# Resized the shared activation-tile pool and re-cut the feed-forward width slices in the decoder-layer kernel

A Trainium2 kernel in Tile, reviewed for correctness before it was run.

## The reference

~~~python
import jax, jax.numpy as jnp
from jax import lax
import numpy as np
D_MODEL = 2048
BATCH = 1
SEQ = 256
DEPTH = 1
EPS = 1e-6
A_HEADS = 16
A_KV_HEADS = 4
A_HEAD_DIM = 64
A_WIDTH = A_HEADS * A_HEAD_DIM
A_KV_WIDTH = A_KV_HEADS * A_HEAD_DIM
WINDOW = 128
BLOCK = 128
ROT_DIM = A_HEAD_DIM // 4
ROPE_THETA = 500000.0
B_HEADS = 8
B_KEY_DIM = 128
B_VAL_DIM = 128
B_KEY_WIDTH = B_HEADS * B_KEY_DIM
B_WIDTH = B_HEADS * B_VAL_DIM
CHUNK = 64
FF_DIM = 5632
PLE_DIM = 256
SPLITS = (A_WIDTH, A_KV_WIDTH, A_KV_WIDTH, B_KEY_WIDTH, B_KEY_WIDTH, B_WIDTH, B_WIDTH, D_MODEL, D_MODEL)
IN_DIM = A_WIDTH + 2 * A_KV_WIDTH + 2 * B_KEY_WIDTH + 2 * B_WIDTH + 2 * D_MODEL
kernel_name = "hybrid_swa_sink_hgrn2_macaron_ple"
def rmsnorm(x, w):
    x32 = x.astype(jnp.float32)
    y = x32 * lax.rsqrt(jnp.mean(x32 * x32, axis=-1, keepdims=True) + EPS)
    return (y * w.astype(jnp.float32)).astype(x.dtype)
def swiglu(h, w_gate, w_up, w_down):
    return (jax.nn.silu(h @ w_gate) * (h @ w_up)) @ w_down
def partial_rope(t, positions):
    t32 = t.astype(jnp.float32)
    rot, rest = t32[..., :ROT_DIM], t32[..., ROT_DIM:]
    inv_freq = jnp.power(jnp.float32(ROPE_THETA), -jnp.arange(0, ROT_DIM, 2, dtype=jnp.float32) / ROT_DIM)
    ang = positions.astype(jnp.float32)[..., None] * inv_freq
    cos, sin = jnp.cos(ang)[:, :, None, :], jnp.sin(ang)[:, :, None, :]
    x1, x2 = rot[..., :ROT_DIM // 2], rot[..., ROT_DIM // 2:]
    out = jnp.concatenate([x1 * cos - x2 * sin, x2 * cos + x1 * sin, rest], axis=-1)
    return out.astype(t.dtype)
def sliding_window_attention(q, k, v, sinks):
    b, s = q.shape[0], q.shape[1]
    nb = s // BLOCK
    g = A_HEADS // A_KV_HEADS
    qb = q.reshape(b, nb, BLOCK, A_KV_HEADS, g, A_HEAD_DIM)
    kb = k.reshape(b, nb, BLOCK, A_KV_HEADS, A_HEAD_DIM)
    vb = v.reshape(b, nb, BLOCK, A_KV_HEADS, A_HEAD_DIM)
    def with_prev(t):
        prev = jnp.pad(t[:, :-1], ((0, 0), (1, 0), (0, 0), (0, 0), (0, 0)))
        return jnp.concatenate([prev, t], axis=2)
    kk, vv = with_prev(kb), with_prev(vb)
    scale = A_HEAD_DIM ** -0.5
    scores = jnp.einsum('bnqhgd,bnkhd->bnhgqk', qb, kk).astype(jnp.float32) * scale
    qi = jnp.arange(BLOCK)[:, None]
    kj = jnp.arange(2 * BLOCK)[None, :]
    dist = qi + BLOCK - kj
    blk = jnp.arange(nb)[:, None, None]
    allowed = (dist >= 0) & (dist < WINDOW) & ((blk > 0) | (kj >= BLOCK))
    scores = jnp.where(allowed[None, :, None, None], scores, -jnp.inf)
    sink = sinks.astype(jnp.float32).reshape(A_KV_HEADS, g)[None, None, :, :, None, None]
    m = jnp.maximum(jnp.max(scores, axis=-1, keepdims=True), sink)
    e = jnp.exp(scores - m)
    denom = jnp.sum(e, axis=-1, keepdims=True) + jnp.exp(sink - m)
    probs = (e / denom).astype(v.dtype)
    o = jnp.einsum('bnhgqk,bnkhd->bnqhgd', probs, vv)
    return o.reshape(b, s, A_WIDTH)
def hgrn2_chunk_step(state, inp):
    q, k, v, log_f = inp
    cum = jnp.cumsum(log_f, axis=2)
    causal = jnp.tril(jnp.ones((CHUNK, CHUNK), dtype=bool))
    diff = cum[:, :, :, None, :] - cum[:, :, None, :, :]
    decay = jnp.exp(jnp.where(causal[None, None, :, :, None], diff, -jnp.inf))
    scores = jnp.einsum('bhtd,bhsd,bhtsd->bhts', q, k, decay)
    o = scores @ v + jnp.einsum('bhtd,bhde->bhte', q * jnp.exp(cum), state)
    last = cum[:, :, -1:, :]
    new_state = jnp.exp(last[:, :, 0, :])[..., None] * state + jnp.einsum('bhsd,bhse->bhde', k * jnp.exp(last - cum), v)
    return new_state, o
def hgrn2(q_pre, f_pre, i_in, lb):
    b, s = q_pre.shape[0], q_pre.shape[1]
    nc = s // CHUNK
    f32 = f_pre.astype(jnp.float32)
    q = jax.nn.silu(q_pre.astype(jnp.float32))
    log_f = jnp.logaddexp(jnp.log(lb), jnp.log1p(-lb) + jax.nn.log_sigmoid(f32))
    k = (1.0 - lb) * jax.nn.sigmoid(-f32)
    v = i_in.astype(jnp.float32)
    def to_chunks(t):
        return t.reshape(b, nc, CHUNK, B_HEADS, t.shape[-1]).transpose(1, 0, 3, 2, 4)
    state0 = jnp.zeros((b, B_HEADS, B_KEY_DIM, B_VAL_DIM), jnp.float32)
    _, o = lax.scan(hgrn2_chunk_step, state0, (to_chunks(q), to_chunks(k), to_chunks(v), to_chunks(log_f)))
    return o.transpose(1, 0, 3, 2, 4).reshape(b, s, B_HEADS, B_VAL_DIM)
def setup_inputs(seed: int = 0) -> dict:
    key = jax.random.key(seed)
    ks = jax.random.split(key, 24)
    def nrm(k, shape, fan_in):
        return jax.random.normal(k, shape, jnp.float32) * fan_in ** -0.5
    def gain(k, shape):
        return 1.0 + 0.02 * jax.random.normal(k, shape, jnp.float32)
    return {
        "x": jax.random.normal(ks[0], (BATCH, SEQ, D_MODEL), jnp.float32),
        "p": jax.random.normal(ks[1], (DEPTH, BATCH, SEQ, PLE_DIM), jnp.float32),
        "positions": jnp.broadcast_to(jnp.arange(SEQ, dtype=jnp.int32), (BATCH, SEQ)),
        "ffn1_norm": gain(ks[2], (DEPTH, D_MODEL)),
        "ffn1_w_gate": nrm(ks[3], (DEPTH, D_MODEL, FF_DIM), D_MODEL),
        "ffn1_w_up": nrm(ks[4], (DEPTH, D_MODEL, FF_DIM), D_MODEL),
        "ffn1_w_down": nrm(ks[5], (DEPTH, FF_DIM, D_MODEL), FF_DIM),
        "mix_norm": gain(ks[6], (DEPTH, D_MODEL)),
        "w_in": nrm(ks[7], (DEPTH, D_MODEL, IN_DIM), D_MODEL),
        "attn_sinks": 0.5 * jax.random.normal(ks[8], (DEPTH, A_HEADS), jnp.float32),
        "hgrn_lower_bound": 0.1 * jax.random.normal(ks[9], (DEPTH + 1, B_KEY_WIDTH), jnp.float32),
        "hgrn_norm": gain(ks[10], (DEPTH, B_WIDTH)),
        "w_up_a": nrm(ks[11], (DEPTH, A_WIDTH, D_MODEL), A_WIDTH),
        "w_up_b": nrm(ks[12], (DEPTH, B_WIDTH, D_MODEL), B_WIDTH),
        "w_out": nrm(ks[13], (DEPTH, D_MODEL, D_MODEL), D_MODEL),
        "ffn2_norm": gain(ks[14], (DEPTH, D_MODEL)),
        "ffn2_w_gate": nrm(ks[15], (DEPTH, D_MODEL, FF_DIM), D_MODEL),
        "ffn2_w_up": nrm(ks[16], (DEPTH, D_MODEL, FF_DIM), D_MODEL),
        "ffn2_w_down": nrm(ks[17], (DEPTH, FF_DIM, D_MODEL), FF_DIM),
        "ple_norm": gain(ks[18], (DEPTH, D_MODEL)),
        "ple_w_gate": nrm(ks[19], (DEPTH, D_MODEL, D_MODEL), D_MODEL),
        "ple_w_proj": nrm(ks[20], (DEPTH, PLE_DIM, D_MODEL), PLE_DIM),
        "final_norm": gain(ks[21], (D_MODEL,)),
    }
def reference(x, p, positions, ffn1_norm, ffn1_w_gate, ffn1_w_up, ffn1_w_down, mix_norm, w_in,
              attn_sinks, hgrn_lower_bound, hgrn_norm, w_up_a, w_up_b, w_out, ffn2_norm,
              ffn2_w_gate, ffn2_w_up, ffn2_w_down, ple_norm, ple_w_gate, ple_w_proj, final_norm):
    b, s = x.shape[0], x.shape[1]
    offsets = np.cumsum(SPLITS)[:-1].tolist()
    lb_all = jnp.cumsum(jax.nn.softmax(hgrn_lower_bound.astype(jnp.float32), axis=0), axis=0)
    for l in range(DEPTH):
        h = rmsnorm(x, ffn1_norm[l])
        x = x + 0.5 * swiglu(h, ffn1_w_gate[l], ffn1_w_up[l], ffn1_w_down[l])
        h = rmsnorm(x, mix_norm[l])
        proj = h @ w_in[l]
        q_a, k_a, v_a, q_b, f_b, i_b, og_b, gate_a, gate_b = jnp.split(proj, offsets, axis=-1)
        q_a = partial_rope(q_a.reshape(b, s, A_HEADS, A_HEAD_DIM), positions)
        k_a = partial_rope(k_a.reshape(b, s, A_KV_HEADS, A_HEAD_DIM), positions)
        v_a = v_a.reshape(b, s, A_KV_HEADS, A_HEAD_DIM)
        out_a = sliding_window_attention(q_a, k_a, v_a, attn_sinks[l])
        lb = lb_all[l].reshape(B_HEADS, B_KEY_DIM)
        o_b = hgrn2(q_b.reshape(b, s, B_HEADS, B_KEY_DIM), f_b.reshape(b, s, B_HEADS, B_KEY_DIM),
                    i_b.reshape(b, s, B_HEADS, B_VAL_DIM), lb)
        o_b = rmsnorm(o_b, hgrn_norm[l].reshape(B_HEADS, B_VAL_DIM)).astype(x.dtype)
        out_b = (o_b * jax.nn.silu(og_b.reshape(b, s, B_HEADS, B_VAL_DIM))).reshape(b, s, B_WIDTH)
        merged = jax.nn.sigmoid(gate_a) * (out_a @ w_up_a[l]) + jax.nn.sigmoid(gate_b) * (out_b @ w_up_b[l])
        x = x + merged @ w_out[l]
        h = rmsnorm(x, ffn2_norm[l])
        x = x + 0.5 * swiglu(h, ffn2_w_gate[l], ffn2_w_up[l], ffn2_w_down[l])
        g = jax.nn.sigmoid(rmsnorm(x, ple_norm[l]) @ ple_w_gate[l])
        x = x + g * (p[l].astype(x.dtype) @ ple_w_proj[l])
    return rmsnorm(x, final_norm)
_drawn_inputs = setup_inputs
def setup_inputs(seed=0):
    import zlib
    import numpy as np
    out = dict(_drawn_inputs(seed))
    spreads = {}
    factors = {'ffn1_norm': 6.663,
     'mix_norm': 6.206,
     'attn_sinks': 200.0,
     'hgrn_lower_bound': 8.0,
     'hgrn_norm': 24.31,
     'ffn2_norm': 25.191,
     'ple_norm': 200.0,
     'final_norm': 21.088,
     'p': 3.05,
     'ple_w_gate': 13.026,
     'ple_w_proj': 3.04}
    for name, (base, spread) in spreads.items():
        noise = np.random.default_rng([zlib.crc32(name.encode()), seed]).standard_normal(out[name].shape)
        drawn = base * np.exp(spread * noise) if base else spread * noise
        out[name] = __import__('jax').numpy.asarray(drawn.astype(out[name].dtype))
    for name, factor in factors.items():
        out[name] = (out[name] * factor).astype(out[name].dtype)
    return out
~~~

## The kernel before

This version passed the check below.

~~~python
import math
from contextlib import ExitStack
import numpy as np
import concourse.bass as bass
import concourse.tile as tile
from concourse import mybir
from concourse._compat import with_exitstack
F32 = mybir.dt.float32
F32R = mybir.dt.float32r
I32 = mybir.dt.int32
U8 = mybir.dt.uint8
AF = mybir.ActivationFunctionType
ALU = mybir.AluOpType
AX = mybir.AxisListType
P = 128
D = 2048
S = 256
KC = D // P
FF = 5632
EPS = 1e-6
LEVELS = (1, 2, 4, 8, 16, 32, 64)
AHEAD = 4
ACTS = 17
PRIO = 3000
class Weights:
    def __init__(self, tc, pool, order, aps):
        self.tc, self.nc, self.pool = tc, tc.nc, pool
        self.order, self.aps = order, aps
        self.done = 0
        self.used = 0
        self.ready = {}
        self.delayed = []
        self.queues = [[], []]
    def later(self, n, fn):
        self.delayed.append([n, fn])
    def pump(self):
        for d in self.delayed:
            d[0] -= 1
        due = [d for d in self.delayed if d[0] <= 0]
        self.delayed = [d for d in self.delayed if d[0] > 0]
        for _, fn in due:
            fn()
        for q, width in zip(self.queues, (1, 2)):
            for task in q[:width]:
                try:
                    next(task)
                except StopIteration:
                    q.remove(task)
    def drain(self):
        while self.delayed or any(self.queues):
            self.pump()
    def prep(self, parts=1):
        nc = self.nc
        i = self.done
        prio = PRIO if i > 12 else 0
        self.done += 1
        name, idx = self.order[i]
        src = self.aps[name]
        for j in idx:
            src = src[j]
        with self.tc.high_priority(offset=prio):
            raw = self.pool.tile([P, 1024], F32, tag="raw", name=f"raw{i}", bufs=6)
            hi = self.pool.tile([P, 1024], F32R, tag="whi", name=f"whi{i}", bufs=5)
            lo = self.pool.tile([P, 1024], F32R, tag="wlo", name=f"wlo{i}", bufs=5)
            n = 1024 // parts
            for p in range(parts):
                c = slice(p * n, (p + 1) * n)
                nc.sync.dma_start(raw[:, c], src[:, c])
                nc.scalar.copy(hi[:, c], raw[:, c])
                nc.vector.tensor_tensor(lo[:, c], raw[:, c], hi[:, c].bitcast(F32), op=ALU.subtract)
        self.ready[i] = (hi, lo)
    def next(self, key):
        i = self.used
        assert self.order[i] == key, (self.order[i], key)
        self.used += 1
        while self.done < min(i + 1 + AHEAD, len(self.order)):
            self.prep()
        self.pump()
        return self.ready.pop(i)
FF_SLICES = [(0, 6), (6, 11)]
MIX = (
    ("i", 0), ("fq", 0), ("fq", 1), ("og", 0), ("kv", 0), ("fq", 2),
    ("q", 0), ("fq", 3), ("q", 1), ("i", 1), ("og", 1),
)
GATES = ((0, 1), (), (2,), (3,))
def weight_order():
    order = []
    def add(name, *idx):
        order.append((name, tuple(idx)))
    def block(name, nb, kg1=8, kg0=0):
        for kg in range(kg0, kg1):
            add(name, kg, nb)
    def ffn(n):
        for a, b in FF_SLICES:
            for c in range(a, b):
                block(f"ffn{n}_gate", c)
                block(f"ffn{n}_up", c)
            for nb in range(4):
                block(f"ffn{n}_down", nb, 2 * b, 2 * a)
    ffn(1)
    for what, j in MIX:
        if what == "fq":
            for h in (2 * j, 2 * j + 1):
                for w in ("w_f", "w_q"):
                    for hh in range(2):
                        add(w, h, hh)
        else:
            block({"i": "w_i", "kv": "w_kv", "q": "w_qa", "og": "w_og"}[what], j)
    for nb in range(4):
        for g in GATES[nb]:
            block("w_ga", g)
            block("w_gb", g)
        block("w_ua", nb, 4)
        block("w_ub", nb, 4)
    for nb in range(4):
        block("w_out", nb)
    ffn(2)
    for nb in range(4):
        block("ple_proj", nb, 1)
        block("ple_gate", nb)
    return order
@with_exitstack
def decoder_layer(ctx: ExitStack, tc: tile.TileContext, io, out):
    nc = tc.nc
    const = ctx.enter_context(tc.tile_pool(name="const", bufs=1))
    sb = ctx.enter_context(tc.tile_pool(name="sb", bufs=1))
    psum = ctx.enter_context(tc.tile_pool(name="psum", bufs=1, space=bass.MemoryType.PSUM))
    def acc(name):
        return psum.tile([P, 512], F32, tag="acc", name=name, bufs=4)
    def misc(shape, name):
        return psum.tile(shape, F32, tag="misc", name=name, bufs=4)
    counter = [0]
    def uid(s):
        counter[0] += 1
        return f"{s}_{counter[0]}"
    def atile(shape=(P, 2, 2, S), dt=F32R, name="act"):
        return sb.tile(list(shape), dt, tag="act", name=uid(name), bufs=ACTS)
    def etile(shape=(P, 512), name="e"):
        return sb.tile(list(shape), F32, tag="e", name=uid(name), bufs=4)
    def gtile(shape=(P, 2, S), name="g"):
        return sb.tile(list(shape), F32, tag="g", name=uid(name), bufs=3)
    ident = const.tile([P, P], F32, name="ident")
    vecs = const.tile([P, 72], F32, name="vecs")
    ones = const.tile([P, P], F32, name="ones")
    nhalf = const.tile([P, 4], F32, name="nhalf")
    nc.gpsimd.memset(nhalf, -0.5)
    nc.gpsimd.memset(ones, 1.0)
    warm = const.tile([P, 4], F32, name="warm")
    nc.scalar.activation(warm, nhalf, AF.Silu)
    nc.scalar.dma_start(vecs, io["vecs"])
    gains = {n: vecs[:, i * KC:(i + 1) * KC] for i, n in enumerate(("ffn1", "mix", "ffn2", "ple"))}
    hgain = vecs[:, 64:72]
    x = [[sb.tile([P, 512], F32, tag=f"x{t}{nb}", name=f"x{t}{nb}") for nb in range(4)] for t in range(2)]
    W = Weights(tc, sb, weight_order(), io)
    def new_hT(stage):
        return [sb.tile([P, 4, 2, S], F32R, tag=f"hT{g}", name=f"hT{stage}{g}") for g in range(4)]
    def split_scaled(dst, src, g, vector=False):
        if vector:
            nc.vector.tensor_scalar(dst[:, 0], src, g, None, op0=ALU.mult)
        else:
            nc.scalar.activation(dst[:, 0], src, AF.Copy, scale=g)
        nc.vector.scalar_tensor_tensor(dst[:, 1], src, g, dst[:, 0].bitcast(F32), op0=ALU.mult, op1=ALU.subtract)
    def square_sum(ss, src):
        junk = etile([P, 512], name="junk")
        nc.scalar.activation(junk[:, 0:src.shape[1]], src, AF.Square, accum_out=ss)
    def inv_rms(ss, stage):
        r = const.tile([P, ss.shape[1]], F32, name=f"rstd{stage}")
        nc.vector.tensor_reduce(r, ss, axis=AX.X, op=ALU.add)
        nc.vector.tensor_scalar(r, r, 1.0 / D, EPS, op0=ALU.mult, op1=ALU.add)
        nc.gpsimd.tensor_tensor(r, r, nhalf[:, 0:ss.shape[1]], op=ALU.pow)
        return r
    def broadcast_cols(r, stage):
        dg = gtile([P, 2, P], name="dg")
        ps = misc([P, S], uid("rb"))
        for t in range(2):
            nc.vector.tensor_scalar(dg[:, t], ident, r[:, t:t + 1], None, op0=ALU.mult)
            nc.tensor.matmul(ps[:, t * P:(t + 1) * P], ones, dg[:, t], start=True, stop=True)
        rB = sb.tile([P, S], F32, tag="rB", name=f"rB{stage}", bufs=1)
        nc.scalar.copy(rB, ps)
        return rB
    def block_a(name, nb, stat, kgs=8, kg0=0, bank=acc):
        ps = [bank(uid("pa")) for _ in range(2)]
        for j in range(kgs):
            parts = [v.rearrange("p (c n) -> p c n", c=2) for v in W.next((name, (kg0 + j, nb)))]
            mm_a(ps, parts, stat, j, (0, 1), j == kgs - 1)
        return ps
    def mm_a(ps, parts, stat, j, ts, last, cols=slice(0, 512)):
        hi, lo = (v[:, :, cols] for v in parts)
        for c in range(2):
            ks = stat(2 * j + c)
            for t in ts:
                tok = slice(t * P, (t + 1) * P)
                nc.tensor.matmul(ps[t], ks[:, 0, tok], hi[:, c], start=(j == 0 and c == 0), stop=False)
                nc.tensor.matmul(ps[t], ks[:, 1, tok], hi[:, c], start=False, stop=False)
        for c in range(2):
            ks = stat(2 * j + c)
            for t in ts:
                tok = slice(t * P, (t + 1) * P)
                nc.tensor.matmul(ps[t], ks[:, 0, tok], lo[:, c], start=False, stop=(last and c == 1))
    def chunk_b(name, f, mov, halves=2):
        ps = acc(uid("pb"))
        for j in range(halves):
            hi, lo = W.next((name, (f, j)))
            hi, lo = (v.rearrange("p (c n) -> p c n", c=8) for v in (hi, lo))
            for c0 in (0, 4):
                k = 8 * j + c0
                mm_b(ps, hi[:, c0:c0 + 4], lo[:, c0:c0 + 4], lambda c: mov(k + c), k == 0, k + 4 == 8 * halves)
        return ps
    def mm_b(ps, hi, lo, mov, first, last):
        for c in range(4 - last):
            nc.tensor.matmul(ps, hi[:, c], mov(c), start=(first and c == 0), stop=False)
        for c in range(4):
            nc.tensor.matmul(ps[:, 0:S], lo[:, c], mov(c)[:, 0], start=False, stop=False)
        if last:
            nc.tensor.matmul(ps, hi[:, 3], mov(3), start=False, stop=True)
    def evac_b(dst, ps, rB=None):
        nc.scalar.copy(dst, ps[:, S:2 * S])
        nc.vector.tensor_tensor(dst, ps[:, 0:S], dst, op=ALU.add)
        if rB is not None:
            nc.vector.tensor_tensor(dst, dst, rB, op=ALU.mult)
    def split(dst, src):
        nc.scalar.copy(dst[:, 0], src)
        nc.vector.tensor_tensor(dst[:, 1], src, dst[:, 0].bitcast(F32), op=ALU.subtract)
    def transpose_split(dst, srcs, kp):
        pt = misc([P, 2, S], uid("tp"))
        for c in range(2):
            for t in range(2):
                i = 2 * kp + c
                nc.tensor.transpose(pt[:, c, t * P:(t + 1) * P], srcs[t][:, i * P:(i + 1) * P], ident)
        nc.scalar.copy(dst[:, :, 0], pt)
        nc.vector.tensor_tensor(dst[:, :, 1], pt, dst[:, :, 0].bitcast(F32), op=ALU.subtract)
    def ffn(n, hT, r_of, on_block):
        stat = lambda k: hT[k // 4][:, k % 4]
        for a, b in FF_SLICES:
            acts = {}
            for c in range(a, b):
                pg = block_a(f"ffn{n}_gate", c, stat)
                e = [etile(name="ff") for _ in range(2)]
                early = n == 1 and c == 0
                if early:
                    for t in range(2):
                        nc.scalar.copy(e[t], pg[t])
                        pg[t] = e[t]
                else:
                    r = r_of()
                    for t in range(2):
                        nc.scalar.activation(e[t], pg[t], AF.Silu, scale=r[:, t:t + 1])
                pu = block_a(f"ffn{n}_up", c, stat)
                if early:
                    r = r_of()
                    for t in range(2):
                        nc.scalar.activation(e[t], pg[t], AF.Silu, scale=r[:, t:t + 1])
                for t in range(2):
                    nc.vector.scalar_tensor_tensor(e[t], pu[t], r[:, t:t + 1], e[t], op0=ALU.mult, op1=ALU.mult)
                for kp in range(2):
                    acts[2 * c + kp] = at = atile()
                    W.later(3 + kp, lambda at=at, e=e, kp=kp: transpose_split(at, e, kp))
            for nb in range(4):
                ps = block_a(f"ffn{n}_down", nb, lambda k: acts[2 * a + k // 2][:, k % 2], 2 * (b - a), 2 * a)
                for t in range(2):
                    nc.vector.scalar_tensor_tensor(x[t][nb], ps[t], 0.5, x[t][nb], op0=ALU.mult, op1=ALU.add)
                if b == FF_SLICES[-1][1]:
                    on_block(nb)
    def next_stage(stage, gain):
        ss = const.tile([P, 2, 4], F32, name=f"ss{stage}")
        hT = new_hT(stage)
        r = []
        def chunks(nb, kp):
            pt = misc([P, 2, S], uid("tx"))
            for c in range(2):
                for t in range(2):
                    i = 2 * kp + c
                    nc.tensor.transpose(pt[:, c, t * P:(t + 1) * P], x[t][nb][:, i * P:(i + 1) * P], ident)
            for c in range(2):
                f = 4 * nb + 2 * kp + c
                split_scaled(hT[nb][:, 2 * kp + c], pt[:, c], gain[:, f:f + 1])
        def on_block(nb):
            for kp in range(2):
                W.later(2 + kp, lambda kp=kp: chunks(nb, kp))
            for t in range(2):
                square_sum(ss[:, t, nb:nb + 1], x[t][nb])
            if nb == 3:
                r.append(inv_rms(ss, stage))
        return hT, on_block, r
    hT = new_hT("f1")
    ss = const.tile([P, 2, 4], F32, name="ssf1")
    def load_xt(i):
        xt = gtile(name="xt")
        nc.sync.dma_start(xt, io["xT"][:, 2 * i:2 * i + 2, :])
        for c in range(2):
            k = 2 * i + c
            split_scaled(hT[k // 4][:, k % 4], xt[:, c], gains["ffn1"][:, k:k + 1], vector=(c == 1 and i < 3))
    def load_in_order(dst, src):
        tc.keep_in_program_order(nc.sync.dma_start(dst, src))
    load_xt(0)
    W.prep(parts=2)
    load_xt(1)
    for i in range(2, 5):
        W.prep()
        load_xt(i)
    for i in range(5, 8):
        W.later(i - 4, lambda i=i: load_xt(i))
    def load_x(t, nb):
        load_in_order(x[t][nb], io["x"][t, nb])
        square_sum(ss[:, t, nb:nb + 1], x[t][nb])
    load_in_order(ident, io["ident"])
    for nb in range(4):
        for t in range(2):
            W.later(5 + 2 * nb + t, lambda t=t, nb=nb: load_x(t, nb))
    first = []
    def r_first():
        if not first:
            first.append(inv_rms(ss, "f1"))
        return first[0]
    lmask = const.tile([P, 8, 64], U8, name="lmask")
    pmask = const.tile([P, P], U8, name="pmask")
    cpT = const.tile([P, 2, P], F32, name="cpT")
    sink = const.tile([P, 16], F32, name="sink")
    neg = const.tile([P, 1], F32, name="neg")
    hlb = const.tile([P, 8, 2], F32, name="hlb")
    pos = const.tile([P, 2], I32, name="pos")
    freq = const.tile([P, 8], F32, name="freq")
    lb = const.tile([P, 8], F32, name="lb")
    omlb = const.tile([P, 8], F32, name="omlb")
    cs = const.tile([P, 2, 2, 16], F32, name="cs")
    def mix_constants():
        for t_, n_ in ((cpT, "cpT"), (sink, "sink"), (hlb, "hlb"), (pos, "pos"), (freq, "freq")):
            load_in_order(t_, io[n_])
        nc.gpsimd.memset(neg, -3.0e38)
        wide = atile([P, 512], I32, name="wide")
        load_in_order(wide, io["masks"][:, 0:512])
        nc.vector.tensor_copy(lmask.rearrange("p a s -> p (a s)"), wide)
        wide = atile([P, P], I32, name="wide")
        load_in_order(wide, io["masks"][:, 512:640])
        nc.vector.tensor_copy(pmask, wide)
        lmx = const.tile([P, 8], F32, name="lmx")
        nc.vector.tensor_tensor(lmx, hlb[:, :, 0], hlb[:, :, 1], op=ALU.max)
        nc.vector.tensor_tensor(hlb, hlb, lmx.unsqueeze(2).to_broadcast([P, 8, 2]), op=ALU.subtract)
        nc.scalar.activation(hlb, hlb, AF.Exp)
        nc.vector.tensor_tensor(lmx, hlb[:, :, 0], hlb[:, :, 1], op=ALU.add)
        nc.vector.reciprocal(lmx, lmx)
        nc.vector.tensor_tensor(lb, hlb[:, :, 0], lmx, op=ALU.mult)
        nc.vector.tensor_scalar(omlb, lb, -1.0, 1.0, op0=ALU.mult, op1=ALU.add)
        ang = const.tile([P, 2, 8], F32, name="ang")
        rnd = const.tile([P, 2, 8], F32, name="rnd")
        big = const.tile([P, 2, 8], F32, name="big")
        part = const.tile([P, 2, 8], F32, name="part")
        posf = const.tile([P, 2], F32, name="posf")
        nc.vector.tensor_copy(posf, pos)
        for t in range(2):
            nc.vector.tensor_scalar(ang[:, t], freq, posf[:, t:t + 1], None, op0=ALU.mult)
        two_pi = 2.0 * math.pi
        pieces = []
        rest = two_pi
        for _ in range(5):
            m, e = math.frexp(rest)
            p_ = math.ldexp(math.floor(m * 128) / 128, e)
            pieces.append(p_)
            rest -= p_
        pieces.append(float(np.float32(rest)))
        magic = 12582912.0
        def turns(dst, src, mul):
            nc.vector.tensor_scalar(dst, src, 1.0 / (two_pi * mul), magic, op0=ALU.mult, op1=ALU.add)
            nc.vector.tensor_scalar(dst, dst, -magic, None, op0=ALU.add)
        def less(a, src, n, mul, i):
            nc.vector.scalar_tensor_tensor(a, n, -pieces[i] * mul, src, op0=ALU.mult, op1=ALU.add)
        turns(big, ang, 4096.0)
        for i in range(4):
            less(part, part if i else ang, big, 4096.0, i)
        turns(rnd, part, 1.0)
        for of_big, i in ((1, 0), (1, 1), (1, 2), (0, 0), (0, 1), (1, 3), (0, 2), (1, 4), (0, 3), (1, 5), (0, 4), (0, 5)):
            less(ang, ang, big if of_big else rnd, 4096.0 if of_big else 1.0, i)
        turns(rnd, ang, 1.0)
        for i in range(6):
            less(ang, ang, rnd, 1.0, i)
        pi_lim = 3.1415925
        nc.vector.tensor_scalar(ang, ang, pi_lim, -pi_lim, op0=ALU.min, op1=ALU.max)
        nc.vector.scalar_tensor_tensor(rnd, ang, -1.0, ang, op0=ALU.mult, op1=ALU.max)
        nc.vector.tensor_scalar(rnd, rnd, -1.0, math.pi / 2, op0=ALU.mult, op1=ALU.add)
        for t in range(2):
            nc.scalar.activation(cs[:, t, 0, 0:8], rnd[:, t], AF.Sin)
            nc.scalar.activation(cs[:, t, 1, 0:8], ang[:, t], AF.Sin)
            nc.vector.tensor_copy(cs[:, t, :, 8:16], cs[:, t, :, 0:8])
    W.later(60, mix_constants)
    mhT, on_block, mrs = next_stage("mx", gains["mix"])
    ffn(1, hT, r_first, on_block)
    hT = mhT
    mr = mrs[0]
    rB = []
    W.later(4, lambda: rB.append(broadcast_cols(mr, "mx")))
    mov_h = lambda k: hT[k // 4][:, k % 4]
    def nat(ps, func=AF.Copy):
        d = atile([P, 2, 512], F32, name="nat")
        for t in range(2):
            nc.scalar.activation(d[:, t], ps[t], func, scale=mr[:, t:t + 1])
        return d
    vb, og = {}, {}
    out_b = [None] * 4
    out_a = [None] * 4
    def rope(q, t, heads):
        v = q.rearrange("p (h d) -> p h d", d=64)[:, 0:heads, 0:16]
        tmp = gtile([P, 2, 8, 16], name="rope")
        for i in range(2):
            nc.vector.tensor_tensor(tmp[:, i, 0:heads], v, cs[:, t, i].unsqueeze(1).to_broadcast([P, heads, 16]), op=ALU.mult)
        nc.vector.tensor_tensor(v[:, :, 0:8], tmp[:, 0, 0:heads, 0:8], tmp[:, 1, 0:heads, 8:16], op=ALU.subtract)
        nc.vector.tensor_tensor(v[:, :, 8:16], tmp[:, 0, 0:heads, 8:16], tmp[:, 1, 0:heads, 0:8], op=ALU.add)
    kvn = []
    kT = []
    def kv_block(ps):
        kds = []
        both = nat(ps)
        for t in range(2):
            n = both[:, t]
            kvn.append(n)
            rope(n, t, 4)
            kd = etile([P, 4, 2, 64], name="kd")
            nc.vector.tensor_copy(kd, n[:, 0:256].rearrange("p (h d) -> p h d", d=64).unsqueeze(2).to_broadcast([P, 4, 2, 64]))
            kds.append(kd)
        yield
        yield
        k2 = atile(dt=F32, name="kT")
        kT.extend(k2[:, i] for i in range(2))
        for t in range(2):
            pt = misc([P, 4, P], uid("kt"))
            for g in range(4):
                nc.tensor.transpose(pt[:, g], kds[t][:, g].rearrange("p a d -> p (a d)"), ident)
            for i in range(2):
                nc.scalar.copy(kT[i][:, :, t * P:(t + 1) * P], pt[:, 2 * i:2 * i + 2])
            yield
    def q_block(ps, j):
        both = nat(ps)
        ns = [both[:, t] for t in range(2)]
        for t in range(2):
            rope(ns[t], t, 8)
        yield
        yield
        q2 = atile(dt=F32, name="qT")
        qT = [q2[:, i] for i in range(2)]
        for t in range(2):
            pt = misc([P, 4, P], uid("qt"))
            for i in range(4):
                nc.tensor.transpose(pt[:, i], ns[t][:, i * P:(i + 1) * P], ident)
            for i in range(2):
                nc.scalar.copy(qT[i][:, :, t * P:(t + 1) * P], pt[:, 2 * i:2 * i + 2])
            yield
        for i in range(2):
            for t in range(2):
                W.queues[1].append(attend(qT[i], 2 * j + i, t))
    def attend(qT, g, t):
        if t == 0:
            out_a[g] = atile(name="oa")
        s = etile([P, 4, P], name="s")
        tok = slice(t * P, (t + 1) * P)
        n = P * (t + 1)
        banks = [misc([P, 2, S], uid("sc")) for _ in range(2)]
        for j in range(2):
            for par in range(2):
                part = slice(par * 64, par * 64 + 64)
                nc.tensor.matmul(banks[par][:, j, 0:n], qT[part, j, tok], kT[g // 2][part, g % 2, 0:n], start=True, stop=True)
        for par in range(2):
            sp = s[:, par::2]
            ps = banks[par]
            nc.scalar.copy(sp, ps[:, :, t * P:t * P + P])
            other = ps[:, :, 0:P] if t else neg.unsqueeze(1).to_broadcast([P, 2, P])
            nc.vector.copy_predicated(sp, pmask.unsqueeze(1).to_broadcast([P, 2, P]), other)
        st = sb.tile([P, 4, 4], F32, tag="stat", name=uid("st"), bufs=4)
        snk = sink[:, 4 * g:4 * g + 4]
        mx, sm, es = st[:, 0], st[:, 1], st[:, 2]
        nc.vector.tensor_reduce(mx, s, axis=AX.X, op=ALU.max)
        nc.vector.scalar_tensor_tensor(mx, mx, 0.125, snk, op0=ALU.mult, op1=ALU.max)
        nc.vector.tensor_tensor(es, snk, mx, op=ALU.subtract)
        nc.vector.tensor_scalar(mx, mx, -1.0, None, op0=ALU.mult)
        for hh in range(4):
            nc.scalar.activation(s[:, hh], s[:, hh], AF.Exp, scale=0.125, bias=mx[:, hh:hh + 1], accum_out=sm[:, hh:hh + 1])
        nc.scalar.activation(es, es, AF.Exp)
        nc.vector.tensor_tensor(sm, sm, es, op=ALU.add)
        nc.vector.reciprocal(sm, sm)
        nc.vector.tensor_tensor(s, s, sm.unsqueeze(2).to_broadcast([P, 4, P]), op=ALU.mult)
        yield
        yield
        yield
        pt = misc([P, 4, P], uid("pt"))
        for hh in range(4):
            nc.tensor.transpose(pt[:, hh], s[:, hh], ident)
        cur = gtile([P, 4, P], name="cur")
        if t == 0:
            nc.scalar.copy(cur, pt)
        else:
            prev = gtile([P, 4, P], name="prev")
            nc.vector.tensor_tensor(cur, pt, cpT[:, 0].unsqueeze(1).to_broadcast([P, 4, P]), op=ALU.mult)
            nc.vector.tensor_tensor(prev, pt, cpT[:, 1].unsqueeze(1).to_broadcast([P, 4, P]), op=ALU.mult)
        yield
        yield
        po = misc([P, 2, P], uid("po"))
        col = slice(256 + g * 64, 256 + g * 64 + 64)
        for par in range(2):
            dst = po[par * 64:par * 64 + 64]
            nc.tensor.matmul(dst, kvn[t][:, col], cur[:, par::2], start=True, stop=(t == 0))
            if t == 1:
                nc.tensor.matmul(dst, kvn[0][:, col], prev[:, par::2], start=False, stop=True)
        for pr in range(2):
            o = out_a[g][:, pr]
            nc.scalar.copy(o[:, 0, tok], po[:, pr])
            nc.vector.tensor_tensor(o[:, 1, tok], po[:, pr], o[:, 0, tok].bitcast(F32), op=ALU.subtract)
    sTs = {}
    def hgrn_scores(z, j):
        zf, zq = z[:, 0], z[:, 1]
        zs = atile(dt=F32, name="zs")
        zp = zs[:, 0]
        sg = etile([P, 2, S], name="sg")
        nc.scalar.activation(zp, zf, AF.Sigmoid)
        nc.scalar.activation(zf, zf, AF.Sigmoid, scale=-1.0)
        nc.scalar.activation(sg, zq, AF.Sigmoid)
        nc.vector.tensor_tensor(zq, zq, sg, op=ALU.mult)
        for i in range(2):
            h = slice(2 * j + i, 2 * j + i + 1)
            nc.vector.tensor_scalar(zp[:, i], zp[:, i], omlb[:, h], lb[:, h], op0=ALU.mult, op1=ALU.add)
            nc.vector.tensor_scalar(zf[:, i], zf[:, i], omlb[:, h], None, op0=ALU.mult)
        k, q, f = (v.rearrange("p a s -> p (a s)") for v in (zf, zq, zp))
        sc = sb.tile([P, 4, 64], F32, tag="sc", name=uid("sc"), bufs=2)
        sT = zs[:, 1].rearrange("p a (b c) -> p (a b) c", c=P)
        sX = sb.tile([P, 2, P], F32, tag="sX", name=uid("sX"), bufs=4)
        sTs[j] = (sT, sX)
        nc.gpsimd.memset(sc, 0.0)
        nc.gpsimd.memset(sT[64:128], 0.0)
        yield
        yield
        yield
        for li in range(-1, len(LEVELS)):
            l = LEVELS[li] if li >= 0 else 1
            ps = misc([P, 4, 64], uid("lv"))
            for i in range(4):
                if l < 64:
                    for a in range(2):
                        c = slice(i * P + a * 64, i * P + a * 64 + 64)
                        nc.tensor.matmul(ps[a * 64:a * 64 + 64, i], k[:, c], q[:, c], start=True, stop=True)
                else:
                    c = i * P
                    nc.tensor.matmul(ps[0:64, i], k[:, c:c + 64], q[:, c + 64:c + P], start=True, stop=True)
            if l < 64:
                nc.vector.copy_predicated(sc, lmask[:, li + 1].unsqueeze(1).to_broadcast([P, 4, 64]), ps)
            else:
                nc.scalar.copy(sT[0:64, :, 64:P], ps[0:64])
            if li < 0:
                nc.vector.tensor_tensor(q, q, f, op=ALU.mult)
            else:
                half = lambda v, u: v.rearrange("p (n u l) -> p n u l", u=2, l=l)[:, :, u, :]
                n = 512 // (2 * l)
                tot = [half(f, u)[:, :, l - 1:l] for u in range(2)]
                nc.vector.tensor_tensor(half(k, 0), half(k, 0), tot[1].to_broadcast([P, n, l]), op=ALU.mult)
                nc.vector.tensor_tensor(half(q, 1), half(q, 1), tot[0].to_broadcast([P, n, l]), op=ALU.mult)
                if l < 64:
                    nc.vector.tensor_tensor(tot[1], tot[1], tot[0], op=ALU.mult)
            yield
        for a in range(2):
            c = slice(a * 64, a * 64 + 64)
            nc.scalar.copy(sT[c, :, c], sc[c])
        ps = misc([P, 2, P], uid("lx"))
        for i in range(2):
            c = i * S
            nc.tensor.matmul(ps[:, i], k[:, c:c + P], q[:, c + P:c + S], start=True, stop=True)
        nc.scalar.copy(sX, ps)
    def hgrn_out(j):
        sT, sX = sTs.pop(j)
        po = misc([P, 4, P], uid("ho"))
        nb = j // 2
        col = [slice(((2 * j + i) % 4) * P, ((2 * j + i) % 4) * P + P) for i in range(2)]
        for i in range(2):
            nc.tensor.matmul(po[:, 2 * i], sT[:, 2 * i], vb[nb][:, 0, col[i]], start=True, stop=True)
            nc.tensor.matmul(po[:, 2 * i + 1], sT[:, 2 * i + 1], vb[nb][:, 1, col[i]], start=True, stop=False)
            nc.tensor.matmul(po[:, 2 * i + 1], sX[:, i], vb[nb][:, 0, col[i]], start=False, stop=True)
        o = etile([P, 4, P], name="ho")
        ss = sb.tile([P, 4], F32, tag="hss", name=uid("hss"), bufs=2)
        for i in range(4):
            nc.scalar.activation(o[:, i], po[:, i], AF.Square, accum_out=ss[:, i:i + 1])
        nc.vector.tensor_scalar(ss, ss, 1.0 / P, EPS, op0=ALU.mult, op1=ALU.add)
        nc.gpsimd.tensor_tensor(ss, ss, nhalf, op=ALU.pow)
        for i in range(4):
            nc.vector.scalar_tensor_tensor(o[:, i], po[:, i], ss[:, i:i + 1], og[nb][:, i % 2, col[i // 2]], op0=ALU.mult, op1=ALU.mult)
        yield
        yield
        yield
        pt = misc([P, 2, S], uid("hp"))
        for i in range(4):
            nc.tensor.transpose(pt[:, i // 2, (i % 2) * P:(i % 2) * P + P], o[:, i], ident)
        out_b[j] = atile(name="ob")
        for i in range(2):
            h = 2 * j + i
            split_scaled(out_b[j][:, i], pt[:, i], hgain[:, h:h + 1])
    for what, j in MIX:
        if what == "fq":
            z = atile(dt=F32, name="z")
            for i in range(2):
                pf = chunk_b("w_f", 2 * j + i, mov_h)
                pq = chunk_b("w_q", 2 * j + i, mov_h)
                evac_b(z[:, 0, i], pf, rB[0])
                evac_b(z[:, 1, i], pq, rB[0])
            W.queues[0].append(hgrn_scores(z, j))
        elif what == "i":
            vb[j] = nat(block_a("w_i", j, mov_h))
        elif what == "og":
            og[j] = nat(block_a("w_og", j, mov_h), AF.Silu)
            W.queues[0].extend(hgrn_out(h) for h in (2 * j, 2 * j + 1))
        elif what == "kv":
            W.queues[1].append(kv_block(block_a("w_kv", j, mov_h)))
        elif what == "q":
            W.queues[1].append(q_block(block_a("w_qa", j, mov_h), j))
    mT = {}
    sga, sgb = {}, {}
    fhT, on_block, frs = next_stage("f2", gains["ffn2"])
    for nb in range(4):
        for g in GATES[nb]:
            sga[g] = nat(block_a("w_ga", g, mov_h), AF.Sigmoid)
            sgb[g] = nat(block_a("w_gb", g, mov_h), AF.Sigmoid)
        if nb == 0:
            W.drain()
        a, b = sga.pop(nb), sgb.pop(nb)
        e = [etile(name="mg") for _ in range(2)]
        pa = block_a("w_ua", nb, lambda k: out_a[k // 2][:, k % 2], 4)
        for t in range(2):
            nc.vector.tensor_tensor(e[t], pa[t], a[:, t], op=ALU.mult)
        pb = block_a("w_ub", nb, lambda k: out_b[k // 2][:, k % 2], 4)
        for t in range(2):
            nc.vector.tensor_tensor(b[:, t], pb[t], b[:, t], op=ALU.mult)
            nc.vector.tensor_tensor(e[t], e[t], b[:, t], op=ALU.add)
        for kp in range(2):
            mT[2 * nb + kp] = m = atile(name="mT")
            W.later(3 + kp, lambda m=m, e=e, kp=kp: transpose_split(m, e, kp))
    for nb in range(4):
        ps = block_a("w_out", nb, lambda k: mT[k // 2][:, k % 2])
        for t in range(2):
            nc.vector.tensor_tensor(x[t][nb], ps[t], x[t][nb], op=ALU.add)
        on_block(nb)
    hT, on_block, prs = next_stage("pl", gains["ple"])
    ffn(2, fhT, lambda: frs[0], on_block)
    praw = gtile(name="praw")
    nc.scalar.dma_start(praw, io["pT"])
    pT = atile(name="pT")
    for c in range(2):
        split(pT[:, c], praw[:, c])
    fn = []
    for i in range(2):
        f_ = atile([P, 2, 512], F32, name="fn")
        for c in range(2):
            nc.scalar.dma_start(f_[:, c], io["fn"][:, (2 * i + c) * 512:(2 * i + c + 1) * 512])
            fn.append(f_[:, c])
    ss = const.tile([P, 2, 5], F32, name="ssend")
    hstat = lambda k: hT[k // 4][:, k % 4]
    def gate_add(t, nb, pg, pp, c):
        sg = gtile([P, 512], name="sgp")
        nc.scalar.activation(sg[:, c], pg, AF.Sigmoid, scale=pr[:, t:t + 1])
        nc.vector.tensor_tensor(sg[:, c], pp, sg[:, c], op=ALU.mult)
        nc.vector.tensor_tensor(x[t][nb][:, c], sg[:, c], x[t][nb][:, c], op=ALU.add)
    pr = prs[0]
    for nb in range(3):
        pp = block_a("ple_proj", nb, lambda k: pT[:, k], kgs=1, bank=lambda n: misc([P, 512], n))
        pg = block_a("ple_gate", nb, hstat)
        for t in range(2):
            gate_add(t, nb, pg[t], pp[t], slice(0, 512))
            square_sum(ss[:, t, nb:nb + 1], x[t][nb])
            nc.vector.tensor_tensor(x[t][nb], x[t][nb], fn[nb], op=ALU.mult)
    pp = block_a("ple_proj", 3, lambda k: pT[:, k], kgs=1, bank=lambda n: misc([P, 512], n))
    quads = [[(acc(uid("pa")) if t == 0 else misc([P, 512], uid("pa")))[:, 0:256] for _ in range(2)] for t in range(2)]
    halves = [slice(0, 256), slice(256, 512)]
    pieces = []
    for j in range(8):
        hi, lo = W.next(("ple_gate", (j, 3)))
        pieces.append([v.rearrange("p (c n) -> p c n", c=2) for v in (hi, lo)])
        if j < 4:
            for c in range(2):
                mm_a([quads[t][c] for t in range(2)], pieces[j], hstat, j, (0, 1), False, halves[c])
    for t in range(2):
        for c, cols in enumerate(halves):
            for j in range(4, 8):
                mm_a([q[c] for q in quads], pieces[j], hstat, j, (t,), j == 7, cols)
            with tc.high_priority(offset=2000):
                gate_add(t, 3, quads[t][c], pp[t][:, cols], cols)
        for c, cols in enumerate(halves):
            square_sum(ss[:, t, 3 + c:4 + c], x[t][3][:, cols])
            nc.vector.tensor_tensor(x[t][3][:, cols], x[t][3][:, cols], fn[3][:, cols], op=ALU.mult)
        r = inv_rms(ss[:, t:t + 1], f"end{t}")
        for nb in range(4):
            rows = out[t * P:(t + 1) * P, nb * 512:(nb + 1) * 512]
            if nb % 2 == 0:
                nc.vector.tensor_scalar(x[t][nb], x[t][nb], r[:, 0:1], None, op0=ALU.mult)
            else:
                nc.scalar.activation(x[t][nb], x[t][nb], AF.Copy, scale=r[:, 0:1])
            nc.sync.dma_start(rows, x[t][nb])
def _pack_a(w):
    k, n = w.shape
    return w.reshape(k // 256, 2, P, n // 512, 512).transpose(0, 3, 2, 1, 4).reshape(k // 256, n // 512, P, 1024)
def _pack_b(w):
    k, f = w.shape
    return w.reshape(k // 1024, 8, P, f // P, P).transpose(3, 0, 2, 1, 4).reshape(f // P, k // 1024, P, 1024)
def _masks():
    i = np.arange(P)
    s, t = i[:, None] % 64, i[None, 0:64]
    lm = [s == t]
    for l in LEVELS:
        lm.append((s // (2 * l) == t // (2 * l)) & (s % (2 * l) < l) & (t % (2 * l) >= l))
    lm = np.concatenate(lm + [i[None, :] > i[:, None]], axis=1).astype(np.int32)
    cp = np.stack([i[:, None] <= i[None, :], i[:, None] > i[None, :]], 1).astype(np.float32)
    return lm, cp
def _layout(a):
    a = {k: np.asarray(v) for k, v in a.items()}
    d = {}
    x = a["x"][0]
    d["x"] = x.reshape(2, P, 4, 512).transpose(0, 2, 1, 3)
    d["xT"] = x.T.reshape(KC, P, S).transpose(1, 0, 2)
    d["pT"] = a["p"][0, 0].T.reshape(2, P, S).transpose(1, 0, 2)
    d["pos"] = a["positions"][0].reshape(2, P).T
    cols = [a[n][0].reshape(KC, P).T for n in ("ffn1_norm", "mix_norm", "ffn2_norm", "ple_norm")]
    d["vecs"] = np.concatenate(cols + [a["hgrn_norm"][0].reshape(8, P).T], axis=1)
    for n in (1, 2):
        for part in ("gate", "up", "down"):
            d[f"ffn{n}_{part}"] = _pack_a(a[f"ffn{n}_w_{part}"][0])
    w = a["w_in"][0]
    d["w_qa"] = _pack_a(w[:, 0:1024])
    d["w_kv"] = _pack_a(w[:, 1024:1536])
    d["w_q"] = _pack_b(w[:, 1536:2560])
    d["w_f"] = _pack_b(w[:, 2560:3584])
    d["w_i"] = _pack_a(w[:, 3584:4608])
    d["w_og"] = _pack_a(w[:, 4608:5632])
    d["w_ga"] = _pack_a(w[:, 5632:7680])
    d["w_gb"] = _pack_a(w[:, 7680:9728])
    d["w_ua"] = _pack_a(a["w_up_a"][0])
    d["w_ub"] = _pack_a(a["w_up_b"][0])
    d["w_out"] = _pack_a(a["w_out"][0])
    d["ple_gate"] = _pack_a(a["ple_w_gate"][0])
    d["ple_proj"] = _pack_a(a["ple_w_proj"][0])
    d["sink"] = np.broadcast_to(a["attn_sinks"][0][None, :], (P, 16))
    d["hlb"] = a["hgrn_lower_bound"].reshape(2, 8, P).transpose(2, 1, 0)
    d["fn"] = np.broadcast_to(a["final_norm"][None, :], (P, D))
    d["masks"], d["cpT"] = _masks()
    d["ident"] = np.eye(P, dtype=np.float32)
    d["freq"] = np.broadcast_to(
        np.power(np.float32(500000.0), -np.arange(0, 16, 2, dtype=np.float32) / np.float32(16))[None, :], (P, 8)
    )
    return {k: np.ascontiguousarray(v) for k, v in d.items()}
def kernel(**inputs):
    import concourse.bacc as _bacc
    from concourse.bass_utils import run_bass_kernel_spmd as _run
    nc = _bacc.Bacc("TRN2", target_bir_lowering=False, num_devices=1)
    arrays, io = {}, {}
    for name, arr in _layout(inputs).items():
        arrays[f"in_{name}"] = arr
        io[name] = nc.dram_tensor(f"in_{name}", arr.shape, mybir.dt.from_np(arr.dtype), kind="ExternalInput").ap()
    out = nc.dram_tensor("out_0", (S, D), F32, kind="ExternalOutput").ap()
    with tile.TileContext(nc) as tc:
        decoder_layer(tc, io, out)
    r = _run(nc, [arrays], core_ids=[0])
    return r.results[0]["out_0"].reshape(1, S, D)
~~~

## The change

The change lowers SBUF use by shrinking the ring of 4 KiB activation tiles (tag "act"). To match, it cuts the 5632-wide feed-forward layer into five slices of three or two 512-column blocks instead of two large ones, so each slice keeps only six or four transposed activation tiles alive before its down projection consumes them. The weight order is generated from the same slice list, so the weight stream stays in step with its consumers. The mixer, merge and PLE stages keep their code and draw from the smaller pool.

~~~diff
--- before.py
+++ after.py
@@ -19,9 +19,9 @@
 FF = 5632
 EPS = 1e-6
 LEVELS = (1, 2, 4, 8, 16, 32, 64)
 AHEAD = 4
-ACTS = 17
+ACTS = 14
 PRIO = 3000
 class Weights:
     def __init__(self, tc, pool, order, aps):
         self.tc, self.nc, self.pool = tc, tc.nc, pool
@@ -76,9 +76,9 @@
         while self.done < min(i + 1 + AHEAD, len(self.order)):
             self.prep()
         self.pump()
         return self.ready.pop(i)
-FF_SLICES = [(0, 6), (6, 11)]
+FF_SLICES = [(0, 3), (3, 5), (5, 7), (7, 9), (9, 11)]
 MIX = (
     ("i", 0), ("fq", 0), ("fq", 1), ("og", 0), ("kv", 0), ("fq", 2),
     ("q", 0), ("fq", 3), ("q", 1), ("i", 1), ("og", 1),
 )
~~~

## The check

The check is the build for the chip, then a run in the instruction-level simulator with its race detector on. The run must end, and the outputs must be finite and agree with the reference within bounds. The ways it can end:

A. it passes
B. a data race: two accesses to the same memory (SBUF, PSUM or DRAM) that nothing orders, a PSUM bank conflict among them
C. a semaphore race: a wait that different increments can meet, or an increment or clear that is not ordered with a wait and can change what the wait sees
D. deadlock or hang: instructions wait on each other for ever, whether the build finds the cycle, the simulator stops, or the run times out
E. NaN or inf turns up in an output or on the way
F. wrong values: finite, but they differ from the reference by more than the check allows
G. a read of memory that was never written or still holds another tile's data, or an access out of bounds
H. the build refuses the kernel: no space, an operand or instruction that the hardware rules do not allow, or a check of the builder such as low-precision accumulation
I. the chip stops the program with an error

## The review, before the run

**Feed-forward slices.** `weight_order` and `ffn` both iterate `FF_SLICES`, so the assertion in `W.next` holds. The slices cover 0..11 without gaps, and `on_block` still fires only for `b == FF_SLICES[-1][1]`.

The tight point is the deferred `W.later(3 + kp, ... transpose_split ...)` in a two-block slice. The last block's tiles are read at j=2 and j=3 of the first down block. They are emitted by the third and fourth pumps, inside `W.next` for j=2 and j=3, just before `mm_a` reads them. That is just in time, so there is no unwritten read. A three-block slice has more slack.

Live tiles are at most about 6 + 4, plus the short-lived "wide" tiles, which is under 14. The residual is now summed in five parts through `scalar_tensor_tensor` with 0.5, so only fp32 rounding changes.

**Mixer.** The "act" tiles here are:
- `vb`, `og`, `z`, `zs`
- the kv nat tile and `kT`
- the q nat tile and `qT`
- `out_a`, `out_b`

Following the pumps, the worst point is about og1, with at most kv, kT, out_b 0–1, zs 2–3, vb1, og1, four out_a and the second qT, which is 13. This is tight but appears to fit, because attention and `hgrn_out` retire during the first gate block.

**Merge stage, the place that deserves the least trust.** All four `out_a` and all four `out_b` tiles are read in every `nb` by `block_a("w_ua", nb, ...)` and `block_a("w_ub", nb, ...)`. These 8 slots stay held until nb=3. Each `nb` adds two `mT` tiles that live until `w_out`. The count against 14 runs as follows:
- nb=0: 8 + gates 0 and 1 (4 tiles) = 12. Gate 0 frees after its multiplies.
- nb=1: mT 0–1 are written in the `w_ua` block; 8 + 2 (gate 1) + 2 = 12. Gate 1 then frees.
- nb=2: mT 2–3 are emitted at pumps 3 and 4 of the `w_ga` 2 block; then `sga[2]` and `sgb[2]` give 8 + 4 + 2 = 14, exactly full. The gate 2 tiles free at the end.
- nb=3: mT 4–5 are emitted at pumps 3 and 4 of the `w_ga` 3 block, before `nat` for `sga[3]`; 8 + 6 = 14, full again. `sga[3]` is the 15th tile and `sgb[3]` the 16th.

No holder can leave before `sga[3]` is written. `out_a` leaves only after nb=3's `w_ua` matmuls, `out_b` after nb=3's `w_ub`, and mT 0–5 after `w_out`.

Reordering could rescue this only if `w_ua` 3 could run first, and PSUM prevents that. `acc` has `bufs=4`, and each `block_a` takes two banks. `w_ga` 3 and `w_gb` 3 fill all four. They are released only by the `nc.scalar.activation(d[:, t], ps[t], ...)` calls that write `sga[3]` and `sgb[3]`.

The cycle is closed: `sga[3]` waits for an act slot, the slot waits for `w_ua` 3, `w_ua` 3 waits for an acc bank, and the bank waits for the write of `sga[3]`. With 17 slots the same point needs 16 and fits. The new slice list relieves only the feed-forward stages and does not touch this peak. Slot cycles of this kind are reported when the kernel is built.

**Other suspicions.**
- SBUF space: the pool only shrinks. PSUM is unchanged at 4 acc + 4 misc, the eight banks per partition that the Trainium skill's "PSUM — Partial Sum Buffer" page gives.
- Races and semaphores: all accesses are Tile-tracked and nothing manual was added.
- Accumulation flags: `start` and `stop` are unchanged. The down block's `kgs` is 6 or 4, and its last matmul still gets `stop`.
- `W.later(60, mix_constants)` now lands in the first slice's down blocks, long before `cs`, `lb` or the masks are read.
- Numerics and operand rules: no instruction form changed.

A 3%, B 0.5%, C 0.5%, D 93%, E 0.5%, F 0.5%, G 0.5%, H 1%, I 0.5%.

Forecast: D

## The result

The version deadlocked.

~~~text
DeadlockException: Deadlock detected!
Tile nat_431_9854 (needed by I-9855, InstActivation from kernel.py::395) is waiting for a slot of tag 'act' of pool 'sb' (bufs=14); all of that tag's slots are held by mT_399_9050, mT_400_9051, mT_409_9222, mT_410_9223, mT_425_9692, mT_426_9693, oa_279_7255, oa_303_7490, oa_335_7891, oa_354_8085, ob_245_6679, ob_253_6811, ob_377_8326, ob_382_8427.
Tile pa_437_10008 (needed by I-10016, InstMatmult from kernel.py::193) is waiting for a slot of tag 'acc' of pool 'psum' (bufs=4); all of that tag's slots are held by pa_427_9694, pa_428_9695, pa_432_9857, pa_433_9858.
Tile whi445_10029 (needed by I-10032, InstTensorCopy from kernel.py::69) is waiting for a slot of tag 'whi' of pool 'sb' (bufs=5); all of that tag's slots are held by whi440_9932, whi441_9950, whi442_9968, whi443_9986, whi444_10011.
Tile raw451_10140 (needed by I-10143, InstDMACopy from kernel.py::68) is waiting for a slot of tag 'raw' of pool 'sb' (bufs=6); all of that tag's slots are held by raw445_10028, raw446_10046, raw447_10064, raw448_10086, raw449_10104, raw450_10122.
If the tiles on a line above must be live at the same time, raise bufs= for their tag or give some of them another tag.
  line 749, in kernel: with tile.TileContext(nc) as tc:
~~~

## The repair

A later version passed the same check. Against the failing version:

~~~diff
--- before.py
+++ after.py
@@ -20,7 +20,7 @@
 EPS = 1e-6
 LEVELS = (1, 2, 4, 8, 16, 32, 64)
 AHEAD = 4
-ACTS = 14
+ACTS = 16
 PRIO = 3000
 class Weights:
     def __init__(self, tc, pool, order, aps):
~~~

## Why

The fault is `ACTS = 14`. The merge stage needs a fifteenth "act" tile while all fourteen others still have reads to come.

**Naming the tiles.** The number in a name comes from `uid`, so it can be counted through the merge loop.
- nb=0 ends with mT_399 and mT_400.
- nb=1 has no gates. It takes mg 401–402, pa 403–404, tp 405–406 and pa 407–408, then mT_409 and mT_410.
- nb=2 takes 411 to 424, then mT_425 and mT_426.
- nb=3 takes pa_427 and pa_428 (`w_ga` 3), tp 429–430, then nat_431, which is `sga[3]`. Next come pa_432 and pa_433 (`w_gb` 3), nat 434 (`sgb[3]`), mg 435–436, and pa_437, the first bank of `w_ua` 3.

**Code order.** The four `oa` and four `ob` tiles are first written before the waiter: in the mixer or, for the last `oa` (354, by `attend`) and the last two `ob` (377 and 382, by `hgrn_out`), during `w_ga` 0. The six `mT` tiles are also first written before it, the last two by the deferred `transpose_split` calls during `w_ga` 3. nat_431 comes next. All the holders' last reads come after it:
- `oa` in `block_a("w_ua", nb, ...)` of nb=3
- `ob` in `block_a("w_ub", nb, ...)` of nb=3
- `mT` in `block_a("w_out", nb, ...)`

4 + 4 + 6 = 14, exactly the list in the message, so nat_431 finds no slot.

**The cycle.** Running `w_ua` 3 early would not break it, because `acc` has `bufs=4`. pa_427 and pa_428 are read only by the activations that write nat_431. pa_432 and pa_433 are read only by those that write nat 434, which follows nat_431 in the same tag. So pa_437 waits for a bank, the bank for nat_431, nat_431 for an act slot, and the earliest slots to fall free need `w_ua` 3.

**The other two lines of the message follow from this.** Counting `weight_order` (264 for the first feed-forward, 88 for MIX, 72 up to the end of nb=2, 16 for gate 3) puts `w_ua` 3 at 440–443 and `w_ub` 3 from 444. whi440 to whi443 therefore hold weights of the blocked block, and whi444 the first of the next. whi445 stalls behind them, and raw451 behind that.

**The repair.** Its only line is `ACTS = 16`. At nb=3 the code-order demand is 8 + 6 + 2 = 16, so both gate tiles get slots, all four banks drain, and `w_ua` 3 runs. `mT[6]` and `mT[7]` are written later, inside `w_out`, when `oa` and `ob` are finished. This cures the shortage; it does not hide it. `FF_SLICES` is unchanged by the repair, so the new slices are not the fault. They also cannot help, since no feed-forward tile is live at this point.

**Not settled.** Fifteen slots were not run. Then `sga[3]` would fit and free two banks, and `w_ua` 3 needs nothing from `sgb[3]`, so the build might still find an order. Whether sixteen slots would do with the old slices was not run either. The failing build never got past this point, so it says nothing of how the second feed-forward and PLE would fare with fourteen.

## On a chip

Nothing would reach the chip: the exception is raised in the build, at `with tile.TileContext(nc) as tc:`, before there is a program to load. This rests on the tool message. The circular need for slots is in the code and is more than a checker's strictness, but no run on a chip is shown.

## The review in hindsight

The review was right, down to the tile. The deciding step was counting the merge stage per `nb` by last read: "nb=3: mT 4–5 are emitted at pumps 3 and 4 of the `w_ga` 3 block, before `nat` for `sga[3]`; 8 + 6 = 14, full again." The message lists those six `mT`, four `oa` and four `ob` tiles.

The second step mattered as much. A full tag alone leaves open whether `w_ua` 3 could be scheduled first. The review closed that by counting `acc` banks, and the message shows pa_437 blocked behind the four gate banks.

One place was thinner. The mixer peak of 13 was given as "appears to fit" without a count per trip. The result bears it out only in that every earlier act tile obtained a slot before nat_431.

## What to carry to other kernels

When a shared tag's `bufs` is cut, count its live tiles by last read in every stage that draws from it, not only in the stage that was restructured to need fewer. Loop inputs read again on every trip hold their slots to the last trip, and outputs saved for a later stage add to them, so the last trip is often the peak. When the tag is full, check whether the holders' readers could run early. If they need a second resource, such as PSUM banks, that only the waiting tile's write can free, the cycle is closed.
